# A change to a kernel

A Trainium2 kernel in raw Bass. Each change is traced through the code before it is run; then its result is given, and at the end why.

## The inputs

From the reference program:

~~~python
D_MODEL = 1024
BATCH = 1
SEQ = 512
DEPTH = 2
PLE_DIM = 256
ROPE_THETA = 500000.0
MAX_POS_OFFSET = 4096
A_HEAD_DIM = 64
A_HEADS = D_MODEL // (2 * A_HEAD_DIM)
A_ROT = A_HEAD_DIM // 4
A_PATTERNS = ((128, 1), (512, 4), (2048, 16))
B_HEADS = D_MODEL // 128
B_Q_LORA = 3 * D_MODEL // 8
B_KV_LORA = D_MODEL // 4
B_NOPE = 64
B_ROPE = 32
B_V = 64
C_HEAD_DIM = 64
C_HEADS = D_MODEL // (2 * C_HEAD_DIM)
C_ROT = C_HEAD_DIM // 4
D_FF = 256 * math.ceil(8 * D_MODEL / 3 / 256)
CONV_WIDTH = 3
Q_BLOCK = 128
LN_EPS = 1e-5
RMS_EPS = 1e-6
NEG_INF = -1e30
N_AB = (DEPTH + 1) // 2
N_C = DEPTH // 2
ALPHA = (2 * DEPTH) ** 0.25
BETA = (8 * DEPTH) ** -0.25
A_WIDTH = A_HEADS * A_HEAD_DIM
AB_IN = 3 * A_WIDTH + B_Q_LORA + B_KV_LORA + B_ROPE
AB_MIX = A_WIDTH + B_HEADS * B_V
C_QK = C_HEADS * 2 * C_HEAD_DIM
C_MIX = C_HEADS * 2 * C_HEAD_DIM
N_BRANCH = 4
BRANCH_WIDTH = D_MODEL // N_BRANCH
HEAD_DIM = 64
NSA_HEADS = BRANCH_WIDTH // HEAD_DIM
NSA_CMP_LEN = 32
def setup_inputs(seed=0):
    out = dict(first_inputs(seed))
    for name, value in second_inputs(seed + 1).items():
        if name != "x":
            out[name + "_2"] = value
    return out
def setup_inputs(seed=0):
    import zlib
    import numpy as np
    out = dict(_drawn_inputs(seed))
    spreads = {}
    factors = {'ab_q_norm': 8.0,
     'ab_kv_norm': 8.0,
     'c_subln': 8.0,
     'ffn_conv_b': 7.645,
     'cmp_pos_2': 5.358,
     'cmp_b1_2': 21.996,
     'cmp_b2_2': 8.0}
    for name, (base, spread) in spreads.items():
        noise = np.random.default_rng([zlib.crc32(name.encode()), seed]).standard_normal(out[name].shape)
        drawn = base * np.exp(spread * noise) if base else spread * noise
        out[name] = __import__('jax').numpy.asarray(drawn.astype(out[name].dtype))
    for name, factor in factors.items():
        out[name] = (out[name] * factor).astype(out[name].dtype)
    return out
~~~

## The kernel

This version passes the check below. Parts that the changes do not touch are left out, as marked.

~~~python
import math
from contextlib import ExitStack
import numpy as np
import concourse.bass as bass
from concourse import mybir
F32 = mybir.dt.float32
F32R = mybir.dt.float32r
BF16 = mybir.dt.bfloat16
I32 = mybir.dt.int32
ALU = mybir.AluOpType
ACT = mybir.ActivationFunctionType
AX_X = mybir.AxisListType.X
P = 128
S = 512
D = 1024
KD = D // P
ST = S // P
DEPTH = 2
HD = 64
A_HEADS = 8
B_HEADS, B_NOPE, B_ROPE, B_QK = 8, 64, 32, 96
Q_LORA, KV_LORA = 384, 256
C_HEADS = 8
FF = 256 * math.ceil(8 * D / 3 / 256)
KF = FF // P
PLE = 256
LN_EPS, RMS_EPS = 1e-5, 1e-6
ALPHA = (2 * DEPTH) ** 0.25
LAMBDA_INIT = 0.8 - 0.6 * math.exp(-0.3)
ROPE_THETA, MASK = 500000.0, -1e30
N_BRANCH, BW = 4, 256
CMP_N, CMP_LEN, CMP_STRIDE = 32, 32, 16
PAD = 16
RING = 2
BLK = 1024
KB = 256
class Tally:
    def __init__(self, keys=()):
        self.value = {}
        for key in keys:
            self.add(key)
    def add(self, key):
        assert key not in self.value, key
        self.value[key] = len(self.value) + 1
    def __getitem__(self, key):
        return self.value[key]
# ... lines 47 to 51 left out
    for layer in range(DEPTH):
# ... lines 53 to 60 left out
    for layer in range(DEPTH):
# ... lines 62 to 70 left out
BLOCKS = block_plan()
AT = {key: n for n, key in enumerate(BLOCKS)}
# ... lines 73 to 104 left out
    for n, key in enumerate(BLOCKS):
        kind, at = key[0], key[1:]
# ... lines 107 to 132 left out
        elif kind in ("gate", "up"):
# ... lines 134 to 193 left out
    bias = np.zeros((P, DEPTH), np.float32)
# ... lines 195 to 204 left out
        col = np.zeros(P, np.float32)
        for lo in range(0, P, width):
# ... lines 207 to 217 left out
def table_pack():
# ... lines 219 to 232 left out
    for lo in range(0, P, B_ROPE):
# ... lines 234 to 242 left out
    half = HD // 8
    inv = np.float32(ROPE_THETA) ** (-np.arange(half, dtype=np.float32) / np.float32(half))
    full = np.zeros(P, np.float32)
    for lo in (0, HD):
# ... lines 247 to 259 left out
    bias = np.where(seen, 0.0, MASK).astype(np.float32).reshape(ST, P, 1, CMP_N)
# ... lines 261 to 290 left out
    for layer in range(DEPTH):
# ... lines 292 to 296 left out
UNITS = attention_units()
# ... lines 298 to 304 left out
    for layer in range(DEPTH):
# ... lines 306 to 308 left out
ROPES_1 = len(ROPES) - 5 * DEPTH
ROPE_AT = {key: n for n, key in enumerate(ROPES)}
N_INPUTS, N_LATER = 5, 4
N_CLEAR = 9
# ... lines 313 to 319 stand in the diff
def build(nc, dram, out):
    ctx = ExitStack()
    with ctx:
        def sb(name, shape, dt=F32):
            return ctx.enter_context(nc.sbuf_tensor(name, shape, dt))
        def sem(name):
            return ctx.enter_context(nc.semaphore(name))
        REGION = 134
        ring = sb("ring", [P, RING, BLK])
        w_parts = [sb("w_hi", [P, RING, BLK], F32R), sb("w_lo", [P, RING, BLK], F32R)]
# ... lines 330 to 341 left out
        std = sb("std", [P, 2, S])
        rstd = sb("rstd", [P, 2, S])
        early_sum = rope_tmp[:, 0, :]
# ... lines 345 to 355 left out
        banks = ctx.enter_context(nc.psum_tensor("bank", [P, 8, S], F32))
        psum = [banks[:, i, :] for i in range(8)]
        def place(kb, *shape):
            at, n = int(kb * KB), int(np.prod(shape))
            assert at + n <= REGION * KB
            v = region[:, at:at + n]
            if len(shape) == 2:
                return v.rearrange("p (a b) -> p a b", a=shape[0])
            if len(shape) == 3:
                return v.rearrange("p (a b c) -> p a b c", a=shape[0], b=shape[1])
            if len(shape) == 4:
                return v.rearrange("p (a b c d) -> p a b c d", a=shape[0], b=shape[1], c=shape[2])
            return v
        def parts(name, kb, *shape, base=region_at):
# ... lines 370 to 375 left out
        def col(name, i=0, rows=slice(0, P)):
            return cols[rows, COLS[name] + i:COLS[name] + i + 1]
# ... lines 378 to 383 left out
        ident, ones = tab("ident", P), tab("ones", P)
        perm_a, perm_b = tab("perm_a", P), tab("perm_b", P)
        inv_count = tab("inv_count", 2 * S).rearrange("p (t s) -> p t s", t=2)
        moving = parts("moving", 0, KD, S)
# ... lines 388 to 407 left out
        v_c = place(96, ST, KD * P)
        square = place(64, KD, S)
        hid_kb = 2 * KF
        hid = parts("hid", 32, KF, S)
# ... lines 412 to 417 stand in the diff
        rope_parts = parts("rope", 0, 2, S, base=prob_at)
        sig_p = place(96, KD, S)
        kcvc = prob[:, 0, :]
        blocks_x = prob[:, 1:3, :].rearrange("p t (l n) -> p (t l) n", n=CMP_N)
# ... lines 422 to 448 left out
        full = [sem(f"slot{i}_full") for i in range(RING)]
        split_hi, split_ready = sem("split_hi"), sem("split_ready")
        hi_ready, parts_ready = sem("hi_ready"), sem("parts_ready")
        x_in = [sem(f"x_in{i}") for i in range(KD // 2)]
        hid_hi, hid_parts = sem("hid_hi"), sem("hid_parts")
        later_in, late_in, unit_set = sem("later_in"), sem("late_in"), sem("unit_set")
        half_done, block_done = sem("half_done"), sem("block_done")
        inputs_in = sem("inputs_in")
        setup_dve, setup_act = sem("setup_dve"), sem("setup_act")
        link_dve, link_act = sem("link_dve"), sem("link_act")
        v_stored = sem("v_stored")
        rope_raw, rope_split, rope_perm, roped = sem("rope_raw"), sem("rope_split"), sem("rope_perm"), sem("roped")
        lat_raw, qb_stored, kb_stored = sem("lat_raw"), sem("qb_stored"), sem("kb_stored")
        squared, summed, std_ready, normed = sem("squared"), sem("summed"), sem("std_ready"), sem("normed")
        scored, maxed, exped, scaled = sem("scored"), sem("maxed"), sem("exped"), sem("scaled")
# ... lines 464 to 469 stand in the diff
        p_loaded, ple_sig, ple_term, x_ple = sem("p_loaded"), sem("ple_sig"), sem("ple_term"), sem("x_ple")
        kpe_spread = sem("kpe_spread")
        inverted, p0_scaled = sem("inverted"), sem("p0_scaled")
        c_inverse, c_spread = sem("c_inverse"), sem("c_spread")
        constants_bf = sem("constants_bf")
        stored, prepared, spread = sem("stored"), sem("prepared"), sem("spread")
        compress_step, cleared, gated = sem("compress_step"), sem("cleared"), sem("gated")
        sig_ready, merged, merge_link, x_next = sem("sig_ready"), sem("merged"), sem("merge_link"), sem("x_next")
        out_stored = sem("out_stored")
        T = {}
        T["v"] = Tally([("A", i) for i in range(4)] + [("B", i) for i in range(4)] + [("C", i) for i in range(8)])
        T["squared"], T["summed"], T["std"], T["normed"] = Tally(), Tally(), Tally(), Tally()
        for n in range(5):
            T["squared"].add(("lat", n))
        for j in range(2):
            T["summed"].add(("lat", j)), T["std"].add(("lat", j))
        for n in range(5):
            T["normed"].add(("lat", n))
        def plan_ln(i):
# ... lines 489 to 494 stand in the diff
        for g in range(2):
            T["summed"].add(("C", g)), T["std"].add(("C", g))
        plan_ln(2), plan_ln(3)
        for i in range(DEPTH + 1):
            for n in range(KD):
                T["squared"].add(("rms", i, n)), T["normed"].add(("rms", i, n))
            T["summed"].add(("rms", i)), T["std"].add(("rms", i))
        T["parts"] = Tally([("x", 0, n) for n in range(KD)] + [("lat", n) for n in range(5)])
        for layer in range(DEPTH):
# ... lines 504 to 508 left out
        for layer in range(DEPTH):
# ... lines 510 to 514 left out
        for layer in range(DEPTH):
            for key in ["gsig", "fl", "ln", "gcol", "vs", "vw", "fq0", "fq1", "fk0", "fk1", "hidk", "hidv", "pool0", "pool1", "cmp_exp", "fv0", "fv1",
                        "fv2", "fv3", "cx0", "cx1", "cb0", "cb1",
                        "pm0", "pm1", "pm2", "pm3", *[f"sr{t}" for t in range(8)], *[f"sg{t}" for t in GATE_ORDER]]:
                T["stored"].add((key, layer))
            for key in ["kcvc", "small", "kskw", "vsvw", "blocks", "hid", "vc", "decay", "cmp_shift", "cmp_p", "cmp_pt", "pooled",
                        "cu0", "cu1", "convy0", "convy1"]:
                T["prepared"].add((key, layer))
# ... lines 523 to 528 stand in the diff
        def done(key):
            return AT[key] + 1
        def both(parts, at):
            return parts[0][at], parts[1][at]
        @block.sync
        def _(sp):
            for s in range(RING):
# ... lines 536 to 542 left out
            with sp.Fori(1, len(BLOCKS) // RING) as it:
                for s in range(RING):
                    sp.wait_ge(split_ready, 2 * RING * it + 2 * (s - RING + 1))
                    sp.dma_start(ring[:, s, :], dram["weights"][RING * it + s]).then_inc(full[s], 16)
            for n in range(len(BLOCKS) // RING * RING, len(BLOCKS)):
                sp.wait_ge(split_ready, 2 * (n - RING + 1))
                sp.dma_start(ring[:, n % RING, :], dram["weights"][n]).then_inc(full[n % RING], 16)
            for n in range(KD):
                sp.wait_ge(normed, T["normed"][("rms", DEPTH, n)])
# ... lines 552 to 554 left out
        def _(pe):
            def half_of(n, h):
                pe.wait_ge(split_ready, 2 * n + (h + 1))
# ... lines 558 to 560 left out
            def passes(bank, lhs, rhs, start, stop):
                pe.matmul(bank, lhs[0], rhs[0], start=start, stop=False, skip_group_check=True)
                pe.matmul(bank, lhs[0], rhs[1], start=False, stop=False, skip_group_check=True)
                return pe.matmul(bank, lhs[1], rhs[0], start=False, stop=stop, skip_group_check=True)
            def cols_of(pair, lo, n):
                return pair[0][:, lo:lo + n], pair[1][:, lo:lo + n]
            def project(key, bank, rhs, ready=None):
                w = arrived(key)
                for k in range(KD):
                    if k == KD // 2:
                        mm.then_inc(half_done, 1)
                        arrived(key, 1)
                    if ready:
                        pe.wait_ge(parts_ready, T["parts"][ready + (k,)])
                    mm = passes(bank, cols_of(w, k * P, P), rhs(k), k == 0, k == KD - 1)
# ... lines 576 to 581 stand in the diff
                    k, p = divmod(j, 3)
                    if j == 12:
                        mm.then_inc(half_done, 1)
                        arrived(key, 1)
                    mm = pe.matmul(bank, cols_of(w, k * P, P)[p == 2], moved(k)[p == 1], start=(j == 0), stop=(j == 23),
                                   skip_group_check=True)
                if part == 2:
                    mm.then_inc(block_done, 1)
            def turn_pairs(job, matrix, rows, raw, n=S):
# ... lines 591 to 594 left out
                bank = psum[4 + g % 2][0:rows, 0:n]
                if g >= ROPES_1:
                    pe.matmul(bank, matrix[0:rows, 0:rows], raw, start=True, stop=True).then_inc(rope_perm, 1)
# ... lines 598 to 601 left out
                pe.matmul(bank, lhs, rope_parts[1][0:rows, g % 2, :], start=False, stop=True).then_inc(rope_perm, 1)
# ... lines 603 to 629 left out
            def heads_in_pairs(units, q, k, v, extra, causal=False, seed=None, between=None):
                turns = [(u, i) for u in units for i in range(ST)]
                halves = [(u, h) for u in units for h in range(2)]
                def values(u, h, tiles):
                    g = GROUP_AT[u]
                    opens = not seed or u[0] == "fox"
                    last = 2 * h + 1 if causal else ST - 1
# ... lines 637 to 676 left out
            def heads_blended(units, q, k, v):
                turns = [(u, i) for u in units for i in range(ST)]
                def values(u, t):
# ... lines 680 to 683 left out
                    mm = pe.matmul(psum[6 + g % 2], v(u, t), pt[:, g % 2, t, :], start=(t == 0), stop=(t == ST - 1),
                                   skip_group_check=True)
# ... lines 686 to 689 left out
                for n, (u, i) in enumerate(turns):
# ... lines 691 to 695 left out
                    for kt in range(ST):
                        mm = pe.transpose(psum[4 + t % 2][:, kt * P:kt * P + P], blend_slot(t, 0)[:, kt * P:kt * P + P], ident)
                    mm.then_inc(turned, 1)
                    if n >= ST:
# ... lines 700 to 718 stand in the diff
                    mm = pe.matmul(bank[:], ones, tile(n), start=(n == 0), stop=(n == count - 1))
                mm.then_inc(summed, 1)
            def mixer_out(i):
                layer = i // 2
                for n in range(KD):
# ... lines 724 to 747 stand in the diff
                    def down(b, it, first=False, last=False):
                        half_of(4 * it + (d0 + b), 0)
                        w = both(w_parts, np.s_[:, (d0 + b) % RING, :])
                        if h == 0:
                            pe.wait_ge(hid_parts, 8 * it + (2 * b + 2 + KF * layer))
                        for j in range(2):
                            if j:
                                mm.then_inc(half_done, 1)
                                half_of(4 * it + (d0 + b), 1)
                            tile = both(hid, np.s_[:, 8 * it + (2 * b + j), :])
# ... lines 758 to 768 stand in the diff
            def project_p(layer, half):
                key = ("pleproj", layer, half)
                w = arrived(key)
                for k in range(2):
                    if k:
                        mm.then_inc(half_done, 1)
                        arrived(key, 1)
                    for n in range(4):
                        mm = passes(psum[4 + n][:], cols_of(w, k * S + n * P, P), both(p_parts, np.s_[:, k, :]), k == 0, k == 1)
                mm.then_inc(block_done, 1)
            def per_layer(layer):
# ... lines 780 to 794 stand in the diff
                for t in range(8):
                    if t < 4:
                        pe.wait_ge(v_stored, T["v"][("A", t)])
                    else:
                        pe.wait_ge(rope_raw, ROPE_AT[("qkA", t - 4)] + 1)
                    project(("qkA", t), psum[t % 4][:], moved)
# ... lines 801 to 854 left out
            def heads_ab(kind):
# ... lines 856 to 864 left out
                half = lambda c: slice(HD * c, HD * c + HD)
# ... lines 866 to 1113 left out
        def _(act):
            linked = [0]
            def link(ins):
                linked[0] += 1
                ins.then_inc(link_act, 1)
                act.wait_ge(link_act, linked[0])
# ... lines 1120 to 1137 left out
            def deviation(key, bank, count, eps, buf):
                act.wait_ge(summed, T["summed"][key])
                act.activation(std[:, buf, :], bank[:], ACT.Sqrt, bias=eps, scale=1.0 / count).then_inc(std_ready, 1)
            def attention(units, causal=False, masked=False, between=None):
# ... lines 1142 to 1149 left out
                for n, (u, i) in enumerate(turns):
                    t = TURN_AT[(u, i)]
                    w = (i + 1) * P if causal else S
                    for c in range(2):
# ... lines 1154 to 1157 left out
                        act.activation(p, p if masked else psum[2 * (t % 2) + c][:, 0:w], ACT.Exp, bias=negmax[:, at:at + 1],
                                       scale=-1.0 if masked else 1.0, accum_out=rowsum[:, at:at + 1]).then_inc(exped, 1)
# ... lines 1160 to 1220 left out
            def mixer_a():
# ... lines 1222 to 1231 left out
                for n in range(5):
                    act.activation(lat_square[:, n, :], lat[:, n, :], ACT.Square).then_inc(squared, 1)
                deviation(("lat", 0), psum[6], Q_LORA, col("eps_rms"), 0)
                deviation(("lat", 1), psum[7], KV_LORA, col("eps_rms"), 1)
            def mixer_b():
                act.wait_ge(block_done, done(("qup", 0)))
                for r in range(2):
                    raw(("qB", r), q_rope[:, r, :], psum[r][:], B_QK ** -0.5)
                for h in range(B_HEADS):
                    act.wait_ge(block_done, done(("qup", 1 + h // 4)))
                    bank = psum[2 + h // 2 if h < 4 else 4 + h // 2]
                    act.activation(q_b[0:B_NOPE, h, :], bank[HD * (h % 2):HD * (h % 2) + HD, :], ACT.Copy,
                                   scale=B_QK ** -0.5).then_inc(qb_stored, 1)
                act.wait_ge(block_done, done(("kvk", 0)))
                for h in range(B_HEADS):
                    act.activation(k_b[0:B_NOPE, h, :], psum[h // 2][HD * (h % 2):HD * (h % 2) + HD, :],
                                   ACT.Copy).then_inc(kb_stored, 1)
                values(range(4), ("kvv", 0), lambda i: v_ab[:, i, :], lambda i: psum[4 + i])
            def split_mix(layer, last, tiles):
                act.wait_ge(block_done, done(last))
# ... lines 1252 to 1267 stand in the diff
                n0 = AT[("gate", layer, 0)]
                act.wait_ge(p_loaded, 16 * (layer + 1))
                upper(("p", layer), p_parts[0][:, :, :], p_in_t)
                with act.Fori(0, KF // 2) as it:
                    for par in range(2):
                        w1 = COLS["conv_w"] + layer * 3 * KF + KF + par
                        b = COLS["conv_b"] + layer * KF + par
                        act.wait_ge(block_done, 4 * it + (n0 + 2 * par + 1))
                        act.activation(conv_t[:, par, :], psum[par][:], ACT.Identity,
                                       scale=cols[:, bass.ds(2 * it + w1, 1)],
                                       bias=cols[:, bass.ds(2 * it + b, 1)]).then_inc(conv_mid, 1)
                        act.wait_ge(conv_done, 2 * it + (par + 1 + KF * layer))
                        act.activation(gelu_t[:, par, :], conv_t[:, par, :], ACT.Gelu_apprx_tanh).then_inc(gelu_done, 1)
                        act.wait_ge(hid_ready, 2 * it + (par + 3 + KF * layer))
                        act.activation(hid[0][:, 2 * it + par, :], gelu_t[:, par, :], ACT.Copy).then_inc(hid_hi, 1)
            def per_layer(layer):
                for n in range(KD):
                    act.wait_ge(block_done, done(("plegate", layer, n)))
# ... lines 1286 to 1315 left out
            def gain(i, n):
# ... lines 1317 to 1320 left out
                if i < DEPTH:
                    act.activation(gained[0][:, n, :], x[:, n, :], ACT.Copy,
                                   scale=col("norm2_g", KD * i + n)).then_inc(hi_ready, 1)
# ... lines 1324 to 1333 left out
            def project_second(layer):
# ... lines 1335 to 1346 left out
                for c in range(2):
                    rows = slice(HD * c, HD * c + HD)
                    ins = act.activation(blocks[rows, :, 0, c, :], blocks_x[rows], ACT.Copy)
# ... lines 1350 to 1424 left out
        def _(dve):
            linked = [0]
            def link(ins):
                linked[0] += 1
                ins.then_inc(link_dve, 1)
                dve.wait_ge(link_dve, linked[0])
# ... lines 1431 to 1446 left out
            def inverse(dst, src, rows):
                link(dve.transpose(dst, src))
                few = inverse_tmp[rows, :]
                link(dve.reciprocal(few, dst.rearrange("p (b r) -> p b r", r=32)[:, :, 0]))
                link(dve.transpose(dst, few.unsqueeze(2).broadcast_to([rows.stop - rows.start, S // 32, 32])))
            def normalize(key, tiles, gains, buf, behind=None, first=None, bank=None):
                dve.wait_ge(std_ready, T["std"][key])
                inverse(rstd[:, buf, :], std[:, buf, :], slice(0, P))
                by = rstd[:, buf, :] if bank is None else bank
                if first:
                    first()
                for n, (dst, src) in enumerate(tiles):
                    if bank is not None and n >= 3:
                        dve.wait_ge(parts_ready, T["parts"][("h2", key[1], n - 3)])
                    dve.scalar_tensor_tensor(out=dst, in0=src, scalar=gains(n), in1=by, op0=ALU.mult,
                                             op1=ALU.mult).then_inc(normed, 1)
                    if behind and n >= 2:
                        behind(n - 2)
                for n in range(max(len(tiles) - 2, 0) if behind else len(tiles), len(tiles)):
                    behind(n)
# ... lines 1467 to 1563 left out
            def mixed_steps():
                def split(n):
                    dve.wait_ge(block_done, done(("kvv", 0)))
                    dve.wait_ge(attended, GROUP_AT[("A" if n < 4 else "B", n % 4)] + 1)
                    split_here(("mix", 0, n), n, mix[:, n, :])
                return [(0 if n < 4 else ST * (n - 3) + 4, lambda n=n: split(n)) for n in range(KD)]
            def latent_steps():
                steps = []
                for j, (name, lo, hi) in enumerate((("q_norm", 0, 3), ("kv_norm", 3, 5))):
                    def scale(j=j, name=name, lo=lo, hi=hi):
# ... lines 1574 to 1576 left out
                for n in range(5):
                    def split(n=n):
                        if n == 0:
                            dve.wait_ge(block_done, done(("kpe", 0)))
                            dve.wait_ge(normed, T["normed"][("lat", 4)])
                        split_here(("lat", n), n, lat[:, n, :])
# ... lines 1583 to 1593 left out
            def heads_ab(kind):
                if kind == "A":
                    dve.wait_ge(later_in, 16 * N_LATER)
                attention([u for u in UNITS if u[0] == kind], lambda u: mix[:, (0 if u[0] == "A" else 4) + u[1], :],
                          masked=kind == "A", first=latent_steps() if kind == "A" else mixed_steps())
            def add_early(tiles, n, early, summed_all):
                ins = dve.tensor_tensor(early_sum, tiles[:, 0, :] if n == 1 else early_sum, tiles[:, n, :], ALU.add)
                if n == early - 1:
# ... lines 1602 to 1637 stand in the diff
                    dve.tensor_tensor(x[:, n, :], hi.bitcast(F32), lo.bitcast(F32), ALU.add)
            def feed_forward(i):
                layer = i // 2
                n0 = AT[("gate", layer, 0)]
                w = COLS["conv_w"] + layer * 3 * KF
                lower(("p", layer), both(p_parts, np.s_[:, :, :]), p_in_t)
                with dve.Fori(0, KF // 2) as it:
                    for par in range(2):
# ... lines 1646 to 1656 left out
                        dve.wait_ge(block_done, 4 * it + (n0 + 2 * par + 2))
                        dve.tensor_tensor(gelu_t[:, par, :], gelu_t[:, par, :], psum[2 + par][:],
                                          ALU.mult).then_inc(hid_ready, 1)
# ... lines 1660 to 1681 left out
            def heads_c():
# ... lines 1683 to 1705 left out
                last = len(turns) - 1
# ... lines 1707 to 1709 left out
                for g in range(2):
# ... lines 1711 to 1713 left out
                    ins = dve.transpose(rstd[:, g, :], inverse_tmp[:, :].unsqueeze(2).broadcast_to([P, S // 32, 32]))
# ... lines 1715 to 1723 left out
            def lower_gained(i, n):
                hi, lo = both(gained, np.s_[:, n, :])
# ... lines 1726 to 1872 left out
            def heads_second(layer):
                def gate(u, c, i):
# ... lines 1875 to 1877 left out
                attention([u for u in UNITS if len(u) == 3 and u[1] == layer],
                          lambda u: mix[:, (6 if u[0] == "fox" else 0) + u[2], :], causal=True, gate=gate,
                          first=convolution_steps(layer))
            def merge(layer):
# ... lines 1882 to 1888 left out
                n0 = AT[("merge", layer, 0, 0)]
                with dve.Fori(0, KD // 4) as it:
                    for d in range(4):
# ... lines 1892 to 1894 left out
                        for i in range(N_BRANCH):
                            ins = dve.tensor_tensor(t[:, i, :], t[:, i, :], psum[4 + i][:], ALU.mult)
                        ins.then_inc(merge_link, 1)
                        dve.wait_ge(merge_link, 16 * it + (4 * d + 1 + 32 * layer))
                        ins = dve.tensor_tensor(t[:, 0:2, :], t[:, 0:2, :], t[:, 2:4, :], ALU.add)
                        ins.then_inc(merge_link, 1)
                        dve.wait_ge(merge_link, 16 * it + (4 * d + 2 + 32 * layer))
                        ins = dve.tensor_tensor(t[:, 0, :], t[:, 0, :], t[:, 1, :], ALU.add)
                        ins.then_inc(merge_link, 1)
                        dve.wait_ge(merge_link, 16 * it + (4 * d + 3 + 32 * layer))
                        hi, lo = both(acc, np.s_[:, 4 * it + d, :])
# ... lines 1906 to 1930 left out
        def _(pool):
            pool.memset(unit[:, :], 1.0).then_inc(unit_set, 1)
            pool.wait_ge(unit_set, 1)
            def split(s, n, used=None):
                pool.wait_ge(full[s], 16 * (n // RING) + 16 if isinstance(n, int) else used[0])
                for h, spent in enumerate((half_done, block_done)):
                    at = slice(h * BLK // 2, (h + 1) * BLK // 2)
                    if used:
                        pool.wait_ge(spent, used[1])
                    pool.tensor_tensor(w_parts[0][:, s, at], ring[:, s, at], unit[:, 0:1].broadcast_to([P, BLK // 2]),
                                       ALU.mult).then_inc(split_hi, 1)
                    pool.wait_ge(split_hi, 2 * n + (h + 1))
                    pool.tensor_tensor(w_parts[1][:, s, at], ring[:, s, at], w_parts[0][:, s, at].bitcast(F32),
                                       ALU.subtract).then_inc(split_ready, 1)
            def split_blocks(lo, hi):
                with pool.Fori(lo // RING, hi // RING) as it:
                    for s in range(RING):
                        split(s, RING * it + s, (16 * it + 16, RING * it + (s - RING + 1)))
            def scale_first(units):
                turns = [(u, i) for u in units for i in range(ST)]
                for n, turn in enumerate(turns):
                    t = TURN_AT[turn]
                    at = 2 * (t % 4)
# ... lines 1954 to 1971 stand in the diff
    nc = bacc.Bacc("TRN2", target_bir_lowering=False, num_devices=1)
    arrays = host_layout({k: np.asarray(v) for k, v in inputs.items()})
    dram = {name: nc.dram_tensor("in_" + name, a.shape, mybir.dt.from_np(a.dtype), kind="ExternalInput").ap()
            for name, a in arrays.items()}
# ... lines 1976 to 1978 left out
    return np.ascontiguousarray(got.transpose(2, 1, 0).reshape(1, S, D))
~~~

## The check

Each version is built for the chip and then run in the instruction-level simulator with its race detector on. The run must end, and the outputs must be finite and agree with the reference within bounds. A version can fail by a data race, a semaphore race, a deadlock, NaN or inf, wrong values, a read of memory that it has not written, or a refusal by the build. The simulator fills memory that was never written with NaN and refuses most reads of bytes that still belong to an earlier tile.

## Change 1, to the kernel above

~~~diff
--- before.py
+++ after.py
@@ -313,7 +313,8 @@
 SETUP = {"rest": 8, "lam_sums": 10, "all": 13}
 _c2 = round((2 * math.pi - 6.28125) * 2 ** 21) / 2 ** 21
 TWO_PI = (6.28125, _c2, 2 * math.pi - 6.28125 - _c2)
-EARLY, EARLY_DOWN = 6, 4
+EARLY = 4
+CENTRED = 4
 EARLY_RMS = (7, 7, 7)
 AHEAD = 2
 GATE_ORDER = (2, 3, 4, 5, 0, 1, 6, 7)
@@ -412,6 +413,8 @@
         conv_t = place(32 + 2 * hid_kb, 2, S)
         gelu_t = place(36 + 2 * hid_kb, 2, S)
         z_ffn = place(16, KD, S)
+        square_sum, late_sum, drift, drift_sq = (place(120 + 2 * j, S) for j in range(4))
+        square_late = place(0, 4, S)
         gained = parts("gained", 80, KD, S)
         p_in_t = place(40 + 2 * hid_kb, 2, S)
         p_parts = parts("p", 0, 2, S, base=prob_at)
@@ -464,6 +467,9 @@
         turned, pt_stored, weighed, attended = sem("turned"), sem("pt_stored"), sem("weighed"), sem("attended")
         z_ready, mean_ready, centered = sem("z_ready"), sem("mean_ready"), sem("centered")
         z_summed, squares_summed = sem("z_summed"), sem("squares_summed")
+        shift_ready, shifted, prescaled, down_out = sem("shift_ready"), sem("shifted"), sem("prescaled"), sem("down_out")
+        square_added, late_summed, variance = sem("square_added"), sem("late_summed"), sem("variance")
+        drift_squared, drift_ready, recentered = sem("drift_squared"), sem("drift_ready"), sem("recentered")
         conv_mid, conv_done, gelu_done, hid_ready = (sem("conv_mid"), sem("conv_done"), sem("gelu_done"),
                                                      sem("hid_ready"))
         conv_mid2 = sem("conv_mid2")
@@ -489,6 +495,15 @@
             for n in range(KD):
                 T["squared"].add(("ln", i, n)), T["normed"].add(("ln", i, n))
             T["summed"].add(("ln", i)), T["std"].add(("ln", i))
+            for n in range(1, KD if i % 2 else KD - 1):
+                T["square_added"].add((i, n))
+            for n in range(direct(i)):
+                T["shifted"].add((i, n))
+            for n in range(direct(i), KD):
+                T["prescaled"].add((i, n))
+        def direct(i):
+            return 4 if i % 2 else 5
+        T["square_added"], T["shifted"], T["prescaled"] = Tally(), Tally(), Tally()
         plan_ln(0), plan_ln(1)
         for n in range(C_HEADS):
             T["squared"].add(("C", n)), T["normed"].add(("C", n))
@@ -523,6 +538,8 @@
         first_c = TURN_AT[("C", 0), 0]
         def blend_slot(t, c):
             return work[:, 2 * (t % 3) + c, :]
+        def scaled_bank(i, n):
+            return psum[(4, 6, 2, 3)[2 * (i % 2) + n % 2]][:]
         def out_bank(u):
             return psum[6] if len(u) == 3 else psum[6 + GROUP_AT[u] % 2]
         block = ctx.enter_context(nc.Block())
@@ -576,6 +593,21 @@
                 mm.then_inc(block_done, 1)
             def moved(k):
                 return both(moving, np.s_[:, k, :])
+            def project_pair(first, two_banks, ready):
+                w = [both(w_parts, np.s_[:, (first + h) % RING, :]) for h in range(2)]
+                for h in range(2):
+                    half_of(first + h, 0)
+                for k in range(KD):
+                    if k == KD // 2:
+                        for h in range(2):
+                            half_of(first + h, 1)
+                    pe.wait_ge(parts_ready, T["parts"][ready + (k,)])
+                    for h in range(2):
+                        mm = passes(two_banks[h], cols_of(w[h], k * P, P), moved(k), k == 0, k == KD - 1)
+                        if k == KD - 3:
+                            mm.then_inc(half_done, 1)
+                        if k == KD - 1:
+                            mm.then_inc(block_done, 1)
             def project_third(key, bank, part):
                 w = arrived(key)
                 for j in range(8 * part, 8 * part + 8):
@@ -700,19 +732,26 @@
                         values(turns[n - ST][0], i)
                 for i in range(ST):
                     values(units[-1], i)
-            def add_mean(i, tile, first=False, last=False):
-                return pe.matmul(psum[6][:], ones, tile, start=first, stop=last, skip_group_check=True)
-            def add_early_mean(i):
+            def shift_of(i):
                 pe.wait_ge(z_summed, i + 1)
-                add_mean(i, early_sum, first=True)
+                pe.matmul(psum[6][:], ones, early_sum, start=True, stop=True).then_inc(shift_ready, 1)
             def residual_norm(i):
+                pe.wait_ge(square_added, T["square_added"][(i, 3 if i % 2 else 6)])
                 if i % 2 == 0:
-                    add_early_mean(i)
-                for n in range(EARLY_DOWN if i % 2 else EARLY, KD):
+                    pe.wait_ge(late_summed, i // 2 + 1)
+                    pe.matmul(psum[5][:], ones, late_sum, start=True, stop=False, skip_group_check=True)
+                for n in range(4 if i % 2 else KD - 1, KD):
                     pe.wait_ge(z_ready, KD * i + n + 1)
-                    mm = add_mean(i, (z_ffn if i % 2 else z)[:, n, :], last=(n == KD - 1))
+                    mm = pe.matmul(psum[5][:], ones, (z_ffn if i % 2 else z)[:, n, :], start=(i % 2 == 1 and n == 4),
+                                   stop=(n == KD - 1), skip_group_check=True)
                 mm.then_inc(mean_ready, 1)
-                sum_squares(("ln", i), psum[7], KD, lambda n: square[:, n, :])
+                if i % 2:
+                    pe.wait_ge(square_added, T["square_added"][(i, KD - 1)])
+                mm = pe.matmul(psum[7][:], ones, square_sum, start=True, stop=(i % 2 == 1), skip_group_check=True)
+                if i % 2 == 0:
+                    pe.wait_ge(squared, T["squared"][("ln", i, KD - 1)])
+                    mm = pe.matmul(psum[7][:], ones, square_late[:, 3, :], start=False, stop=True, skip_group_check=True)
+                mm.then_inc(summed, 1)
             def sum_squares(key, bank, count, tile, names=None):
                 for n in range(count):
                     pe.wait_ge(squared, T["squared"][names(n) if names else key + (n,)])
@@ -724,24 +763,29 @@
                     if n >= 4:
                         pe.wait_ge(z_ready, KD * i + n - 3)
                     project(("mixout", layer, n), psum[n % 4][:], moved, ready=("mix", layer) if n == 0 else None)
+                    if n == 4:
+                        shift_of(i)
             def feed_forward(i):
                 layer = i // 2
                 n0 = AT[("gate", layer, 0)]
-                with pe.Fori(0, KF // 2) as it:
+                pe.wait_ge(hid_ready, KF * layer + 1)
+                project_pair(n0, (psum[0][:], psum[2][:]), ("ln", i - 1))
+                def gate_and_up(it, par):
+                    pe.wait_ge(hid_ready, 2 * it + (par + 1 + KF * layer))
+                    for half in range(2):
+                        b = n0 + 2 * par + half
+                        half_of(4 * it + b, 0)
+                        w = both(w_parts, np.s_[:, b % RING, :])
+                        for k in range(KD):
+                            if k == KD // 2:
+                                mm.then_inc(half_done, 1)
+                                half_of(4 * it + b, 1)
+                            mm = passes(psum[2 * half + par][:], cols_of(w, k * P, P), moved(k), k == 0, k == KD - 1)
+                        mm.then_inc(block_done, 1)
+                gate_and_up(0, 1)
+                with pe.Fori(1, KF // 2) as it:
                     for par in range(2):
-                        pe.wait_ge(hid_ready, 2 * it + (par + 1 + KF * layer))
-                        for half in range(2):
-                            b = n0 + 2 * par + half
-                            half_of(4 * it + b, 0)
-                            w = both(w_parts, np.s_[:, b % RING, :])
-                            for k in range(KD):
-                                if k == KD // 2:
-                                    mm.then_inc(half_done, 1)
-                                    half_of(4 * it + b, 1)
-                                if par == half == 0:
-                                    pe.wait_ge(parts_ready, T["parts"][("ln", i - 1, k)])
-                                mm = passes(psum[2 * half + par][:], cols_of(w, k * P, P), moved(k), k == 0, k == KD - 1)
-                            mm.then_inc(block_done, 1)
+                        gate_and_up(it, par)
                 for h in range(2):
                     banks = psum[4:8] if h == 0 else psum[0:4]
                     d0 = AT[("down", layer, h, 0)]
@@ -758,11 +802,13 @@
                             for n in range(4):
                                 mm = passes(banks[n][:], cols_of(w, j * S + n * P, P), tile, first and j == 0,
                                             last and j == 1)
+                                if h == 1 and b == 6 and j == 1 and n < 3:
+                                    mm.then_inc(down_out, 1)
                         mm.then_inc(block_done, 1)
                     for b in range(3):
                         down(b, 0, first=(b == 0))
                     if h == 1:
-                        add_early_mean(i)
+                        shift_of(i)
                     with pe.Fori(0, 2) as it:
                         for b in range(3, 7):
                             down(b, it)
@@ -780,15 +826,17 @@
                 for n in range(KD):
                     if n == 0:
                         pe.wait_ge(parts_ready, T["parts"][("p", layer)])
-                        pe.wait_ge(std_ready, T["std"][("ln", 2 * layer + 1)])
+                        pe.wait_ge(centered, CENTRED * (2 * layer + 2))
+                        pe.wait_ge(drift_ready, 2 * layer + 2)
                         project_p(layer, 0)
+                        project_pair(AT[("plegate", layer, 0)], (psum[0][:], psum[1][:]), ("ln", 2 * layer + 1))
                     if n == 5:
                         pe.wait_ge(x_ple, KD * layer + 4)
                         project_p(layer, 1)
                     if n >= 4:
                         pe.wait_ge(ple_sig, KD * layer + n - 3)
-                    project(("plegate", layer, n), psum[n % 4][:], moved,
-                            ready=("ln", 2 * layer + 1) if n == 0 else None)
+                    if n >= 2:
+                        project(("plegate", layer, n), psum[n % 4][:], moved)
             def mixer_a():
                 tokens_values([("vA", i) for i in range(4)], moved, [psum[i][:] for i in range(4)], S, 2, ready=("x", 0))
                 pe.wait_ge(inputs_in, 16 * N_INPUTS)
@@ -1252,16 +1300,38 @@
                 for n in tiles:
                     act.wait_ge(normed, T["normed"][("C", n)])
                     upper(("mix", layer, n), moving[0][:, n, :], mix[:, n, :])
+            def scaled_ahead(i):
+                tiles = z_ffn if i % 2 else z
+                act.wait_ge(block_done, done(("down", i // 2, 0, 0) if i % 2 else ("mixout", i // 2, 0)))
+                for n in range(direct(i), KD):
+                    act.activation(tiles[:, n, :], x[:, n, :], ACT.Copy, scale=ALPHA).then_inc(prescaled, 1)
             def norm_squares(i):
                 src = z_ffn if i % 2 else z
+                scaled_ahead(i)
+                through_bank = range(1, 4 if i % 2 else KD - 1)
                 for n in range(KD):
-                    act.wait_ge(centered, KD * i + n + 1)
-                    act.activation(square[:, n, :], src[:, n, :], ACT.Square).then_inc(squared, 1)
-                deviation(("ln", i), psum[7], D, col("eps_ln"), 0)
+                    if n < direct(i):
+                        act.wait_ge(shifted, T["shifted"][(i, n)])
+                    else:
+                        act.wait_ge(z_ready, KD * i + n + 1)
+                    if n == 0:
+                        dst = square_sum
+                    elif n in through_bank:
+                        if n >= 3:
+                            act.wait_ge(square_added, T["square_added"][(i, n - 2)])
+                        dst = psum[4 + n % 2][:]
+                    else:
+                        dst = square_late[:, n - 4, :]
+                    act.activation(dst, src[:, n, :], ACT.Square).then_inc(squared, 1)
+                act.wait_ge(mean_ready, i + 1)
+                act.activation(drift_sq, psum[5][:], ACT.Square, scale=1.0 / D).then_inc(drift_squared, 1)
+                act.activation(drift, psum[5][:], ACT.Copy, scale=1.0 / D).then_inc(drift_ready, 1)
+                act.wait_ge(variance, i + 1)
+                act.activation(std[:, 0, :], std[:, 1, :], ACT.Sqrt, bias=col("eps_ln")).then_inc(std_ready, 1)
                 name = ("ln_mix_b", "ln_ffn_b")[i % 2]
                 for n in range(KD):
                     act.wait_ge(normed, T["normed"][("ln", i, n)])
-                    act.activation(moving[0][:, n, :], src[:, n, :], ACT.Identity,
+                    act.activation(moving[0][:, n, :], scaled_bank(i, n), ACT.Identity,
                                    bias=col(name, KD * (i // 2) + n)).then_inc(hi_ready, 1)
             def feed_forward(i):
                 layer = i // 2
@@ -1602,36 +1672,103 @@
                     ins.then_inc(summed_all, 1)
                 else:
                     link(ins)
+            def shift(i, n):
+                tiles = z_ffn if i % 2 else z
+                return dve.scalar_tensor_tensor(out=tiles[:, n, :], in0=psum[6][:], scalar=-1.0 / (EARLY * P),
+                                                in1=tiles[:, n, :], op0=ALU.mult, op1=ALU.add)
+            def add_squares(i, n):
+                dve.wait_ge(squared, T["squared"][("ln", i, n)])
+                if n > 1:
+                    dve.wait_ge(square_added, T["square_added"][(i, n - 1)])
+                src = square_late[:, n - 4, :] if i % 2 and n >= 4 else psum[4 + n % 2][:]
+                dve.tensor_tensor(square_sum, src, square_sum, ALU.add).then_inc(square_added, 1)
             def residual(i):
                 layer = i // 2
-                for n in range(KD):
+                tiles = z_ffn if i % 2 else z
+                def bank_of(n):
                     if i % 2 == 0:
                         dve.wait_ge(block_done, done(("mixout", layer, n)))
-                        bank = psum[n % 4]
+                        return psum[n % 4][:]
+                    if n < 4:
+                        dve.wait_ge(block_done, done(("down", layer, 0, KF // 2 - 1)))
+                        return psum[4 + n][:]
+                    if n < KD - 1:
+                        dve.wait_ge(down_out, 6 * layer + n)
                     else:
-                        dve.wait_ge(block_done, done(("down", layer, n // 4, KF // 2 - 1)))
-                        bank = psum[4 + n] if n < 4 else psum[n - 4]
-                    tiles = z_ffn if i % 2 else z
-                    dve.scalar_tensor_tensor(out=tiles[:, n, :], in0=x[:, n, :], scalar=ALPHA, in1=bank[:],
+                        dve.wait_ge(block_done, done(("down", layer, 1, KF // 2 - 1)))
+                    return psum[n - 4][:]
+                def add_product(n):
+                    dve.tensor_tensor(tiles[:, n, :], bank_of(n), tiles[:, n, :], ALU.add).then_inc(z_ready, 1)
+                for n in range(direct(i)):
+                    dve.scalar_tensor_tensor(out=tiles[:, n, :], in0=x[:, n, :], scalar=ALPHA, in1=bank_of(n),
                                              op0=ALU.mult, op1=ALU.add).then_inc(z_ready, 1)
-                    early = EARLY_DOWN if i % 2 else EARLY
-                    if 0 < n < early:
+                    if 0 < n < EARLY:
                         dve.wait_ge(z_ready, KD * i + n + 1)
-                        add_early(tiles, n, early, z_summed)
+                        add_early(tiles, n, EARLY, z_summed)
+                dve.wait_ge(shift_ready, i + 1)
+                dve.wait_ge(z_ready, KD * i + direct(i))
+                for n in range(direct(i)):
+                    shift(i, n).then_inc(shifted, 1)
+                for n in range(direct(i), KD):
+                    dve.wait_ge(prescaled, T["prescaled"][(i, n)])
+                    ins = shift(i, n)
+                link(ins)
+                if i % 2:
+                    for n in range(1, 4):
+                        add_squares(i, n)
+                    for n in range(4, KD):
+                        add_product(n)
+                    for n in range(4, KD):
+                        add_squares(i, n)
+                    return
+                add_squares(i, 1)
+                add_squares(i, 2)
+                add_product(5)
+                add_squares(i, 3)
+                dve.wait_ge(z_ready, KD * i + 6)
+                link(dve.tensor_tensor(late_sum, z[:, 4, :], z[:, 5, :], ALU.add))
+                add_squares(i, 4)
+                add_squares(i, 5)
+                add_product(6)
+                dve.wait_ge(z_ready, KD * i + 7)
+                dve.tensor_tensor(late_sum, late_sum, z[:, 6, :], ALU.add).then_inc(late_summed, 1)
+                add_squares(i, 6)
+                add_product(7)
             def norm(i):
                 t = z_ffn if i % 2 else z
-                dve.wait_ge(mean_ready, i + 1)
-                for n in range(KD):
-                    dve.scalar_tensor_tensor(out=t[:, n, :], in0=psum[6][:], scalar=-1.0 / D, in1=t[:, n, :],
+                gain, bias = (("ln_mix_g", "ln_mix_b"), ("ln_ffn_g", "ln_ffn_b"))[i % 2]
+                def centre(n):
+                    dve.scalar_tensor_tensor(out=t[:, n, :], in0=psum[5][:], scalar=-1.0 / D, in1=t[:, n, :],
                                              op0=ALU.mult, op1=ALU.add).then_inc(centered, 1)
-                gain, bias = (("ln_mix_g", "ln_mix_b"), ("ln_ffn_g", "ln_ffn_b"))[i % 2]
                 def lower_biased(n):
                     hi, lo = both(moving, np.s_[:, n, :])
                     dve.wait_ge(hi_ready, T["parts"][("ln", i, n)])
-                    dve.scalar_tensor_tensor(out=lo, in0=t[:, n, :], scalar=col(bias, KD * (i // 2) + n), in1=hi.bitcast(F32),
-                                             op0=ALU.add, op1=ALU.subtract).then_inc(parts_ready, 1)
-                normalize(("ln", i), [(t[:, n, :], t[:, n, :]) for n in range(KD)],
-                          lambda n: col(gain, KD * (i // 2) + n), 0, lower_biased)
+                    dve.scalar_tensor_tensor(out=lo, in0=scaled_bank(i, n), scalar=col(bias, KD * (i // 2) + n),
+                                             in1=hi.bitcast(F32), op0=ALU.add, op1=ALU.subtract).then_inc(parts_ready, 1)
+                dve.wait_ge(mean_ready, i + 1)
+                dve.wait_ge(z_ready, KD * i + KD)
+                early = 1 if i % 2 else 2
+                for n in range(early):
+                    centre(n)
+                dve.wait_ge(drift_squared, i + 1)
+                dve.wait_ge(summed, T["summed"][("ln", i)])
+                dve.scalar_tensor_tensor(out=std[:, 1, :], in0=psum[7][:], scalar=1.0 / D, in1=drift_sq, op0=ALU.mult,
+                                         op1=ALU.subtract).then_inc(variance, 1)
+                for n in range(early, CENTRED):
+                    centre(n)
+                dve.wait_ge(std_ready, T["std"][("ln", i)])
+                inverse(rstd[:, 0, :], std[:, 0, :], slice(0, P))
+                dve.wait_ge(centered, CENTRED * (i + 1))
+                for n in range(KD):
+                    if n >= 2:
+                        lower_biased(n - 2)
+                        dve.wait_ge(parts_ready, T["parts"][("ln", i, n - 2)])
+                    if n >= CENTRED:
+                        dve.wait_ge(recentered, (KD - CENTRED) * i + n - CENTRED + 1)
+                    dve.scalar_tensor_tensor(out=scaled_bank(i, n), in0=t[:, n, :], scalar=col(gain, KD * (i // 2) + n),
+                                             in1=rstd[:, 0, :], op0=ALU.mult, op1=ALU.mult).then_inc(normed, 1)
+                lower_biased(KD - 2)
+                lower_biased(KD - 1)
                 dve.wait_ge(parts_ready, T["parts"][("ln", i, KD - 1)])
                 for n in range(KD):
                     hi, lo = both(moving, np.s_[:, n, :])
@@ -1954,18 +2091,30 @@
                     pool.wait_ge(inverted, n + 1)
                     pool.tensor_tensor(blend_slot(t, 0), blend_slot(t, 0), rownorm[:, at:at + 1].broadcast_to([P, S]),
                                        ALU.mult).then_inc(p0_scaled, 1)
+            def recentre(i):
+                tiles = z_ffn if i % 2 else z
+                pool.wait_ge(drift_ready, i + 1)
+                for n in range(CENTRED, KD):
+                    pool.tensor_tensor(tiles[:, n, :], tiles[:, n, :], drift, ALU.subtract).then_inc(recentered, 1)
+            def split_up_to(lo, hi):
+                even = min(-(-lo // RING) * RING, hi)
+                for n in range(lo, even):
+                    split(n % RING, n, (16 * (n // RING) + 16, n - RING + 1))
+                whole = max(hi // RING * RING, even)
+                if whole > even:
+                    split_blocks(even, whole)
+                for n in range(whole, hi):
+                    split(n % RING, n, (16 * (n // RING) + 16, n - RING + 1))
             for s in range(RING):
                 split(s, s)
-            ahead = AT[("mixout", 1, 0)] + RING
-            split_blocks(RING, ahead // RING * RING)
-            for n in range(ahead // RING * RING, ahead):
-                split(n % RING, n, (16 * (n // RING) + 16, n - RING + 1))
-            scale_first([u for u in UNITS if u[0] == "C"])
-            for n in range(ahead, -(-ahead // RING) * RING):
-                split(n % RING, n, (16 * (n // RING) + 16, n - RING + 1))
-            split_blocks(-(-ahead // RING) * RING, len(BLOCKS) // RING * RING)
-            for n in range(len(BLOCKS) // RING * RING, len(BLOCKS)):
-                split(n % RING, n, (16 * (n // RING) + 16, n - RING + 1))
+            at = RING
+            for key, between in ((("gate", 0, 0), lambda: recentre(0)), (("pleproj", 0, 0), lambda: recentre(1)),
+                                 (("mixout", 1, 0), lambda: scale_first([u for u in UNITS if u[0] == "C"])),
+                                 (("gate", 1, 0), lambda: recentre(2)), (("pleproj", 1, 0), lambda: recentre(3))):
+                split_up_to(at, AT[key] + RING)
+                at = AT[key] + RING
+                between()
+            split_up_to(at, len(BLOCKS))
 def kernel(**inputs):
     import concourse.bacc as bacc
     from concourse.bass_utils import run_bass_kernel_spmd
~~~

### Trace

1. Hunks in diff order.
   - Constants: `EARLY = 4`, `CENTRED = 4`; `EARLY_DOWN` goes.
   - Places: `square_sum, late_sum, drift, drift_sq` at 120, 122, 124, 126 KiB; `square_late` at 0..8 KiB.
   - Ten new semaphores; three new tallies; `direct`; `scaled_bank` (banks 4/6 for even i, 2/3 for odd).
   - PE: `project_pair`, `shift_of` (bank 6), new `residual_norm` (banks 5, 7), a peeled first trip of the gate loop, `down_out`, `per_layer` waits.
   - ACT: `scaled_ahead`, squares into banks 4/5 and SBUF, `drift`, a new Sqrt.
   - DVE: `shift`, `add_squares`, new `residual` and `norm`.
   - Pool: `recentre` and `split_up_to`.

2. Space and aliases. FF = 2816, KF = 22, hid_kb = 44. `hid` is 32..120, `conv_t` 120..124, `gelu_t` 124..128, `p_in_t` 128..132, REGION 134. The four new tiles end at 128, so they fit and alias `conv_t`/`gelu_t`. `moving` is hi 0..16, lo 16..32, so `square_late` aliases hi tiles 0..3 and `z_ffn` aliases lo. Each alias needs an order.

3. Does `square_late` overwrite a `moving` tile still being read? Even i writes only index 3, after `z_ready` KD*i+8, which follows `add_product(7)` and so mixout 7. Odd i writes after `add_product(4)`, behind `down_out`, long after the last up matmul. ACT rewrites `moving[0]` after `normed`. That comes after `summed` (even), or after DVE's own reads (odd). Ordered.

4. `conv_t`/`gelu_t` aliases, even i: the next writer is ACT after the gate's `block_done`. The gate waits for all `parts_ready` of ("ln", i), and those follow `recentered` and the variance read. Odd i: ACT writes `square_sum` after `shifted`, which follows `block_done` of down half 0, which waited for `hid_parts`. Closed. Who occupied 120..128 before an even i lies partly in lines left out. The write comes after mixout 4, when all mix parts are already split.

5. Residual, i = 0. DVE does tiles 0..4 with banks 0..3 and 0; `z_summed` comes at n = 3. PE runs `shift_of` after mixout 4, needing `z_ready` 1 for that project. DVE then waits `shift_ready` 1 and shifts 0..4, then 5..7 behind `prescaled` 1..3. ACT does the prescale once mixout 0 is done, before any square, so no cycle. `link(ins)` closes the shifts before `add_product`.

6. The ACT/DVE square pipeline, i = 0. ACT: n=0 to `square_sum`, 1 to bank 5, 2 to bank 4, 3 waits `square_added` 1, 4 waits 2, 5 waits 3 and `z_ready` 6, 6 waits 4 and `z_ready` 7, 7 waits `z_ready` 8. DVE: sq1, sq2, prod5, sq3, late sum, sq4, sq5, prod6, late sum, sq6, prod7. Each ACT wait is met by an earlier DVE item, and each DVE wait by an earlier ACT item: sq5 needs square 5, which needs prod5 and sq3. No deadlock, and bank reuse waits for the read two steps back.

7. Residual, i = 1. `square_added` continues at 7..13, `shifted` 6..9, `prescaled` 4..7. Tiles 0..3 come from banks 4..7 after down half 0. `shift_of` in bank 6 waits `z_summed`, reached only after bank 7 was read. Squares go to banks 5, 4, 5 after `shifted`. `prescaled` writes lo tiles 4..7 after down block 0, so the up matmuls have passed.

8. Does `down_out` count correctly? It sits in `down(6, it)` under `pe.Fori(0, 2)`, so it increments 3 on each of two trips: 6 per layer. Trip 1 is the last block, 4+6 = 10 of 0..10. Waits 6*layer + 4, 5, 6 meet increments 4, 5, 6, the final sums in banks 0, 1, 2; n = 7 waits `block_done`. The suspicion that trip 0 would release them is closed by `6 * layer + n` starting at 4. The Trainium skill's tensor engine page says MATMULs start and complete in program order, so the last pass suffices.

9. Arithmetic. Tiles 0..3 after subtracting their own mean over 512 channels sum to zero, so `psum[5]` needs only 4..7: `late_sum` (4+5+6) plus tile 7 for even i, four matmuls with start at n = 4 for odd. `psum[7]/D - drift_sq` is the variance. Even squares are 0..6 in `square_sum` plus `square_late[:, 3]`; odd holds all eight. `centre` does tiles 0..3 and `recentre` 4..7. Correct.

10. Bank 5. PE starts the mean after `square_added` (i, 6) or (i, 3), covering the last bank 5 square. After `mean_ready` ACT reads bank 5 for `drift_sq` and `drift` while DVE `centre` reads it too. These are reads only, so no value changes by order. The PSUM page warns that on silicon even two reads of one bank by two engines raise a collision. Nothing orders these two. The check's B speaks of accesses that nothing orders, a bank conflict among them; whether the simulator counts read against read is not shown. This is the open risk.

11. Banks of `scaled_bank`. Even: 4 was last read by sq6, 6 by the shifts, both on DVE. Odd: 2 and 3 by prod6 and prod7. Tile n is written after `lower_biased(n - 2)` and its `parts_ready` wait, and that waited `hi_ready` from ACT's read. Odd `lo` overwrites the `z_ffn` tile of the same n, already copied into the bank. Each DVE instruction has at most one PSUM input, legal by the PSUM page; PSUM outputs are fp32.

12. `per_layer`. `project_p` writes banks 4..7 after `centered` 4*(2*layer+2), covering DVE's reads of 5 and 7, and `drift_ready`, covering ACT's of 5. The pair writes banks 0 and 1, whose reads PE awaited through `z_ready`. Project 2 writes bank 2 only after the pair awaited all eight `parts_ready`, hence the last reads of banks 2 and 3. Closed.

13. `project_pair`. Both ring slots are held at once. `half_done` rises at k = 5 for each, after the first half (k < 4) was used; `block_done` at k = 7 in block order. One of each per block, as before. Of PE's blocks, Pool's split of the second block needs only the block before the pair, which is pleproj for the plegate pair. The first trip's up bank is 2, matching `psum[2 * half + par]`; the pair, the peeled `gate_and_up(0, 1)` and `Fori(1, 11)` make 44 blocks.

14. Pool. It splits through `AT[key] + 1`, then blocks on `drift_ready`. `drift_ready(0)` needs mixout only, `drift_ready(1)` down only, both below the split limit. `recentre(1)` precedes the split of plegate 1, but PE's wait there is not on Pool's path. `split_up_to` handles an odd bound with single splits using the same counts. `recentre` writes tiles after PE's mean read, and after ACT's squares in front of `drift` on its strict FIFO. DVE waits `recentered` 4*i + n - 3, so 1..4 then 5..8.

15. Forecast: no deadlock, count error, wrong sum or unordered write came out of the printed lines. The riskiest new access is bank 5, read by ACT for `drift` beside `centre`: both follow `mean_ready` and both only read, and PE's next write there waits for `centered` and `drift_ready` in odd i, or comes behind `parts_ready` in even i. A pass is forecast; the read-against-read collision and the hidden aliases are the residue.

Verdict before the run: it passes the check (chance of passing: 74 in 100).

### Result

The version failed with a data race.

~~~text
PsumBankConflict: PSUM bank conflict (core 0): DVE READ(bank) and the earlier Activation READ(bank) both use PSUM bank 5, partitions 0-31, and nothing orders them: the earlier instruction is Activation instruction #188 and engine DVE is only synchronized with Activation instructions through #185.
Prior Instruction I-10440 : ACT Activation out=[dt.float32@region_set+31744:[[34304, 128], [1, 512]]] in=[dt.float32@bank_set+2560:[[4096, 128], [1, 512]], 0, 0.0009765625, 0] func=ActivationFunctionType.Copy  update:S[drift_ready]++1
Current Instruction I-12546 : DVE TensorScalarPtr wait:S[z_ready]>=8 out=[dt.float32@region_set+8192:[[34304, 128], [1, 512]]] in=[dt.float32@bank_set+2560:[[4096, 128], [1, 512]], -0.0009765625, dt.float32@region_set+8192:[[34304, 128], [1, 512]]] op0=AluOpType.mult reverse0=False op1=AluOpType.add reverse1=False apply_transpose=False is_tensor_scalar_addr=False is_scalar_tensor_tensor=True is_tensor_tensor_scan=False negate_second_output=False  update:S[centered]++1
~~~

## Trying a fix

Step 10 found it: ACT's Copy into `drift`, which raises `drift_ready`, and DVE's `centre`, which raises `centered`, read `psum[5]` unordered behind `mean_ready`; DVE knows Activation only through #185, the Copy is #188. DVE must wait for `drift_ready` before its first `centre`.

~~~diff
--- before.py
+++ after.py
@@ -1747,4 +1747,5 @@
                                              in1=hi.bitcast(F32), op0=ALU.add, op1=ALU.subtract).then_inc(parts_ready, 1)
                 dve.wait_ge(mean_ready, i + 1)
+                dve.wait_ge(drift_ready, i + 1)
                 dve.wait_ge(z_ready, KD * i + KD)
                 early = 1 if i % 2 else 2
~~~

`drift_ready` rises once per norm, on ACT's second and last read of bank 5, so `i + 1` puts both reads before every `centre`. ACT reaches it after `mean_ready` alone and waits for `variance` only afterwards, so no cycle forms. No count or space changes. The remaining risk is a later fault that the stop at i = 0 hid, in odd norms, the paired projections or lines left out; the printed bank orders there hold. Chance of passing: 80 in 100.

The patched version passed the check.

The pass confirms that ordering ACT's two reads before DVE's centres closes the reported fault and uncovers no other; a chip did not run it. The patch cures the fault and gives up the overlap of the early `centre` calls with those reads. "DVE must wait" is too strong: any semaphore order between the reads that closes no cycle of waits would do, in either direction.

## Why change 1 failed

The Trainium skill's PSUM page decides it: two engines may not use one bank and quadrant at once, reads against reads included. Before the change the centring read bank 6, which ACT did not read there: its squares waited for `centered` and took SBUF tiles. A run on a chip could go wrong too where the reads overlap in time: the page measures ScalarE-read against VectorE-read raising `PSUM_COLLISION` with wrong data.

The trace in hindsight. Step 10 found the exact pair and the page's rule, then left it as "the open risk" with "whether the simulator counts read against read is not shown". The page counts reads against reads, so the step already held a fault, and the check as printed fails a data race. It has no part "B" that speaks of a bank conflict, though step 10 claims one. "These are reads only, so no value changes by order" is false on the chip where the reads overlap: the page says that colliding readers mostly get wrong data. Step 15 repeated "only read" and forecast a pass.

The failing version shows it: `drift_squared` and `drift_ready` are incremented by the two ACT reads, and in the printed lines DVE waits for `drift_squared` only after `early` calls of `centre`, and for `drift_ready` nowhere. With `early` at 2 in even norms and 1 in odd ones, those first centres are unordered against both ACT reads. The later ones are behind the Square's increment but not the Copy's. The patched version puts all four behind the Copy.

To carry over. When a change lets two of TensorE, ScalarE and VectorE use the same bank and quadrant of PSUM, look for an order by semaphores between the two accesses; two reads that nothing orders count as well.
